# A fourth split-weight buffer from the w_o product onward, placed in the idle half of BH and BL, with a deeper split look-ahead

A Trainium2 kernel in raw Bass, reviewed for correctness before it was run.

## The reference

~~~python
import jax, jax.numpy as jnp
from jax import lax
import numpy as np
import math
D_MODEL = 2048
BATCH = 1
SEQ = 256
DEPTH = 1
ROPE_THETA = 500000.0
NORM_EPS = 1e-6
BLOCK = 128
MAX_POS_OFFSET = 1024
MLA_HEADS = D_MODEL // 128
MLA_NOPE = 128
MLA_ROPE = 64
MLA_V = 128
MLA_QK = MLA_NOPE + MLA_ROPE
MLA_KV_RANK = D_MODEL // 4
MLA_WIDTH = MLA_HEADS * MLA_V
DIL_GROUPS = ((128, 1), (512, 4), (2048, 16))
DIL_N_GROUPS = 3
DIL_HEADS = D_MODEL // 256
DIL_HEAD_DIM = 128
DIL_ROT = DIL_HEAD_DIM // 4
DIL_WIDTH = DIL_HEADS * DIL_HEAD_DIM
DIL_QKV = 3 * DIL_N_GROUPS * DIL_WIDTH
IN_SIZES = (MLA_HEADS * MLA_QK, MLA_KV_RANK + MLA_ROPE, MLA_WIDTH, DIL_QKV, DIL_WIDTH, D_MODEL, D_MODEL)
IN_SPLITS = (3072, 3648, 5696, 14912, 15936, 17984)
IN_TOTAL = 20032
def rms_norm(x, g):
    xf = x.astype(jnp.float32)
    y = xf * lax.rsqrt(jnp.mean(jnp.square(xf), axis=-1, keepdims=True) + NORM_EPS)
    return (y * g.astype(jnp.float32)).astype(x.dtype)
def rotary(x, positions):
    r = x.shape[-1]
    inv_freq = 1.0 / (ROPE_THETA ** (jnp.arange(0, r, 2, dtype=jnp.float32) / r))
    ang = positions.astype(jnp.float32)[:, :, None, None] * inv_freq
    cos, sin = jnp.cos(ang), jnp.sin(ang)
    xf = x.astype(jnp.float32)
    x1, x2 = xf[..., : r // 2], xf[..., r // 2:]
    return jnp.concatenate([x1 * cos - x2 * sin, x2 * cos + x1 * sin], axis=-1).astype(x.dtype)
def partial_rotary(x, positions):
    return jnp.concatenate([rotary(x[..., :DIL_ROT], positions), x[..., DIL_ROT:]], axis=-1)
def causal_dense_attention(q, k, v):
    B, S, H, Dk = q.shape
    n_blk = S // BLOCK
    scale = Dk ** -0.5
    qb = jnp.moveaxis(q.reshape(B, n_blk, BLOCK, H, Dk), 1, 0)
    k_pos = jnp.arange(S)
    def one_block(args):
        q_blk, blk = args
        s = jnp.einsum('bqhd,bkhd->bhqk', q_blk, k, preferred_element_type=jnp.float32) * scale
        q_pos = blk * BLOCK + jnp.arange(BLOCK)
        s = jnp.where(k_pos[None, :] <= q_pos[:, None], s, -jnp.inf)
        p = jax.nn.softmax(s, axis=-1)
        return jnp.einsum('bhqk,bkhd->bqhd', p.astype(v.dtype), v)
    out = lax.map(one_block, (qb, jnp.arange(n_blk)))
    return jnp.moveaxis(out, 0, 1).reshape(B, S, H, v.shape[-1])
def dilated_group_attention(q, k, v, window, dilation):
    B, S, H, D = q.shape
    n_steps = window // dilation
    span = dilation * BLOCK
    s_pad = -(-S // span) * span
    n_blk = s_pad // span
    def to_blocks(t):
        t = jnp.pad(t, ((0, 0), (0, s_pad - S), (0, 0), (0, 0)))
        t = jnp.swapaxes(t.reshape(B, s_pad // dilation, dilation, H, D), 1, 2)
        return t.reshape(B, dilation, n_blk, BLOCK, H, D)
    def with_prev(t):
        prev = jnp.pad(t[:, :, :-1], ((0, 0), (0, 0), (1, 0), (0, 0), (0, 0), (0, 0)))
        return jnp.concatenate([prev, t], axis=3)
    qb = to_blocks(q)
    kb = with_prev(to_blocks(k))
    vb = with_prev(to_blocks(v))
    s = jnp.einsum('brnqhd,brnkhd->brnhqk', qb, kb, preferred_element_type=jnp.float32) * (D ** -0.5)
    q_idx = BLOCK + jnp.arange(BLOCK)[:, None]
    k_idx = jnp.arange(2 * BLOCK)[None, :]
    rel = q_idx - k_idx
    band = (rel >= 0) & (rel <= n_steps)
    has_prev = (jnp.arange(n_blk) > 0)[:, None, None] | (k_idx >= BLOCK)[None]
    valid = band[None] & has_prev
    s = jnp.where(valid[None, None, :, None], s, -jnp.inf)
    m = jnp.max(s, axis=-1, keepdims=True)
    e = jnp.exp(s - m)
    l = jnp.sum(e, axis=-1, keepdims=True)
    o = jnp.einsum('brnhqk,brnkhd->brnqhd', (e / l).astype(v.dtype), vb)
    lse = jnp.swapaxes((m + jnp.log(l))[..., 0], 3, 4)
    def from_blocks(t):
        t = t.reshape((B, dilation, s_pad // dilation) + t.shape[4:])
        t = jnp.swapaxes(t, 1, 2)
        return t.reshape((B, s_pad) + t.shape[3:])[:, :S]
    return from_blocks(o), from_blocks(lse)
def mla_branch(q_all, kv_a, positions, g_kv, w_kv_b):
    B, S, _ = q_all.shape
    q = q_all.reshape(B, S, MLA_HEADS, MLA_QK)
    q = jnp.concatenate([q[..., :MLA_NOPE], rotary(q[..., MLA_NOPE:], positions)], axis=-1)
    c_kv = rms_norm(kv_a[..., :MLA_KV_RANK], g_kv)
    k_pe = rotary(kv_a[..., MLA_KV_RANK:][:, :, None, :], positions)
    kv = jnp.einsum('bsr,rhe->bshe', c_kv, w_kv_b.reshape(MLA_KV_RANK, MLA_HEADS, MLA_NOPE + MLA_V))
    k = jnp.concatenate([kv[..., :MLA_NOPE], jnp.broadcast_to(k_pe, (B, S, MLA_HEADS, MLA_ROPE))], axis=-1)
    v = kv[..., MLA_NOPE:]
    return causal_dense_attention(q, k, v).reshape(B, S, MLA_WIDTH)
def dilated_branch(qkv, positions):
    B, S, _ = qkv.shape
    qkv = qkv.reshape(B, S, 3, DIL_N_GROUPS * DIL_HEADS, DIL_HEAD_DIM)
    q = partial_rotary(qkv[:, :, 0], positions).reshape(B, S, DIL_N_GROUPS, DIL_HEADS, DIL_HEAD_DIM)
    k = partial_rotary(qkv[:, :, 1], positions).reshape(B, S, DIL_N_GROUPS, DIL_HEADS, DIL_HEAD_DIM)
    v = qkv[:, :, 2].reshape(B, S, DIL_N_GROUPS, DIL_HEADS, DIL_HEAD_DIM)
    outs, lses = [], []
    for g, (window, dilation) in enumerate(DIL_GROUPS):
        o, lse = dilated_group_attention(q[:, :, g], k[:, :, g], v[:, :, g], window, dilation)
        outs.append(o)
        lses.append(lse)
    wts = jax.nn.softmax(jnp.stack(lses, axis=0), axis=0)
    o = jnp.sum(wts[..., None] * jnp.stack(outs, axis=0).astype(jnp.float32), axis=0)
    return o.astype(qkv.dtype).reshape(B, S, DIL_WIDTH)
def first_inputs(seed: int = 0) -> dict:
    key = jax.random.key(seed)
    ks = jax.random.split(key, 16)
    def nrm(k, shape, fan_in):
        return jax.random.normal(k, shape, jnp.float32) * (fan_in ** -0.5)
    x = jax.random.normal(ks[0], (BATCH, SEQ, D_MODEL), jnp.float32)
    c = jax.random.normal(ks[1], (BATCH, D_MODEL), jnp.float32)
    offset = jax.random.randint(ks[2], (BATCH, 1), 0, MAX_POS_OFFSET, dtype=jnp.int32)
    positions = jnp.arange(SEQ, dtype=jnp.int32)[None, :] + offset
    w_ada = nrm(ks[3], (DEPTH, D_MODEL, 3 * D_MODEL), D_MODEL)
    b_ada = 0.02 * jax.random.normal(ks[4], (DEPTH, 3 * D_MODEL), jnp.float32)
    g_pre = 1.0 + 0.02 * jax.random.normal(ks[5], (DEPTH, D_MODEL), jnp.float32)
    g_post = 1.0 + 0.02 * jax.random.normal(ks[6], (DEPTH, D_MODEL), jnp.float32)
    w_in = nrm(ks[7], (DEPTH, D_MODEL, IN_TOTAL), D_MODEL)
    g_kv = 1.0 + 0.02 * jax.random.normal(ks[8], (DEPTH, MLA_KV_RANK), jnp.float32)
    w_kv_b = nrm(ks[9], (DEPTH, MLA_KV_RANK, MLA_HEADS * (MLA_NOPE + MLA_V)), MLA_KV_RANK)
    w_mla_proj = nrm(ks[10], (DEPTH, MLA_WIDTH, D_MODEL), MLA_WIDTH)
    w_dil_proj = nrm(ks[11], (DEPTH, DIL_WIDTH, D_MODEL), DIL_WIDTH)
    w_o = nrm(ks[12], (DEPTH, D_MODEL, D_MODEL), D_MODEL)
    return {'x': x, 'c': c, 'positions': positions, 'w_ada': w_ada, 'b_ada': b_ada,
            'g_pre': g_pre, 'g_post': g_post, 'w_in': w_in, 'g_kv': g_kv, 'w_kv_b': w_kv_b,
            'w_mla_proj': w_mla_proj, 'w_dil_proj': w_dil_proj, 'w_o': w_o}
def first_block(x, c, positions, w_ada, b_ada, g_pre, g_post, w_in, g_kv, w_kv_b,
              w_mla_proj, w_dil_proj, w_o):
    for layer in range(DEPTH):
        mod = jnp.einsum('bd,de->be', jax.nn.silu(c), w_ada[layer]) + b_ada[layer]
        shift, scale, gate = jnp.split(mod, 3, axis=-1)
        h = rms_norm(x, g_pre[layer]) * (1.0 + scale[:, None, :]) + shift[:, None, :]
        proj = jnp.einsum('bsd,de->bse', h, w_in[layer])
        q_mla, kv_a, z_mla, qkv_dil, z_dil, gl_mla, gl_dil = jnp.split(proj, IN_SPLITS, axis=-1)
        a = mla_branch(q_mla, kv_a, positions, g_kv[layer], w_kv_b[layer]) * jax.nn.silu(z_mla)
        y_mla = jnp.einsum('bse,ed->bsd', a, w_mla_proj[layer])
        bb = dilated_branch(qkv_dil, positions) * jax.nn.silu(z_dil)
        y_dil = jnp.einsum('bse,ed->bsd', bb, w_dil_proj[layer])
        merged = jax.nn.sigmoid(gl_mla) * y_mla + jax.nn.sigmoid(gl_dil) * y_dil
        out = jnp.einsum('bsd,de->bse', merged, w_o[layer])
        x = x + gate[:, None, :] * rms_norm(out, g_post[layer])
    return x
DEPTH_2 = 2
N_A_LAYERS = DEPTH_2 // 2
N_B_LAYERS = DEPTH_2 - N_A_LAYERS
HEAD_DIM = 128
N_HEADS = D_MODEL // HEAD_DIM
N_KV_A = 4
GROUP_A = N_HEADS // N_KV_A
IDX_HEADS = 16
IDX_DIM = 64
INDEX_TOPK = 256
PLE_DIM = 256
ROPE_THETA_2 = 10000.0
A_BLOCK = 64
B_BLOCK = 128
LN_EPS = 1e-5
DN_ALPHA = (2 * DEPTH_2) ** 0.25
DN_BETA = (8 * DEPTH_2) ** -0.25
ATTN_W = N_HEADS * HEAD_DIM
KV_W_A = N_KV_A * HEAD_DIM
A_SPLITS = (ATTN_W, KV_W_A, KV_W_A, ATTN_W, IDX_HEADS * IDX_DIM, IDX_HEADS, IDX_DIM)
A_IN_WIDTH = sum(A_SPLITS)
NEG_BIG = -1e30
def _split(h, sizes):
    idx, acc = [], 0
    for s in sizes[:-1]:
        acc += s
        idx.append(acc)
    return jnp.split(h, idx, axis=-1)
def _layer_norm(x, g, b):
    xf = x.astype(jnp.float32)
    mu = jnp.mean(xf, axis=-1, keepdims=True)
    var = jnp.mean(jnp.square(xf - mu), axis=-1, keepdims=True)
    y = (xf - mu) * lax.rsqrt(var + LN_EPS) * g.astype(jnp.float32) + b.astype(jnp.float32)
    return y.astype(x.dtype)
def _rope(x, pos):
    half = x.shape[-1] // 2
    inv = ROPE_THETA_2 ** (-jnp.arange(half, dtype=jnp.float32) / half)
    ang = pos.astype(jnp.float32)[..., None] * inv
    cos = jnp.cos(ang)[:, :, None, :]
    sin = jnp.sin(ang)[:, :, None, :]
    xf = x.astype(jnp.float32)
    x1, x2 = xf[..., :half], xf[..., half:]
    return jnp.concatenate([x1 * cos - x2 * sin, x2 * cos + x1 * sin], axis=-1).astype(x.dtype)
def _to_blocks(a, blk):
    b, s = a.shape[0], a.shape[1]
    return a.reshape(b, s // blk, blk, *a.shape[2:]).swapaxes(0, 1)
def _dsa_mixer(x, pos, w_in, w_out):
    B, S, _ = x.shape
    h = x @ w_in
    q, k, v, g, qi, wi, ki = _split(h, A_SPLITS)
    q = _rope(q.reshape(B, S, N_HEADS, HEAD_DIM), pos)
    k = _rope(k.reshape(B, S, N_KV_A, HEAD_DIM), pos)
    v = v.reshape(B, S, N_KV_A, HEAD_DIM)
    qi = _rope(qi.reshape(B, S, IDX_HEADS, IDX_DIM), pos)
    ki = _rope(ki.reshape(B, S, 1, IDX_DIM), pos)[:, :, 0]
    wi = wi.astype(jnp.float32) * (IDX_HEADS ** -0.5 * IDX_DIM ** -0.5)
    k_top = min(INDEX_TOPK, S // 4)
    n_blk = S // A_BLOCK
    key_pos = jnp.arange(S)
    scale = HEAD_DIM ** -0.5
    def block(args):
        i, qb, qib, wib = args
        t = i * A_BLOCK + jnp.arange(A_BLOCK)
        dots = jnp.einsum('bqhd,bsd->bqhs', qib, ki, preferred_element_type=jnp.float32)
        score = jnp.einsum('bqhs,bqh->bqs', jax.nn.relu(dots), wib)
        causal = key_pos[None, :] <= t[:, None]
        score = jnp.where(causal[None], score, NEG_BIG)
        _, sel = lax.top_k(score, k_top)
        valid = sel <= t[None, :, None]
        ks = jax.vmap(lambda kb, ib: kb[ib])(k, sel)
        vs = jax.vmap(lambda vb, ib: vb[ib])(v, sel)
        qg = qb.reshape(B, A_BLOCK, N_KV_A, GROUP_A, HEAD_DIM)
        s = jnp.einsum('bqgrd,bqkgd->bqgrk', qg, ks, preferred_element_type=jnp.float32) * scale
        s = jnp.where(valid[:, :, None, None, :], s, -jnp.inf)
        pr = jax.nn.softmax(s, axis=-1).astype(vs.dtype)
        o = jnp.einsum('bqgrk,bqkgd->bqgrd', pr, vs)
        return o.reshape(B, A_BLOCK, ATTN_W)
    o = lax.map(block, (jnp.arange(n_blk), _to_blocks(q, A_BLOCK),
                        _to_blocks(qi, A_BLOCK), _to_blocks(wi, A_BLOCK)))
    o = o.swapaxes(0, 1).reshape(B, S, ATTN_W)
    return (o * jax.nn.silu(g)) @ w_out
def _stick_breaking_mixer(x, k, v, w_q, w_out):
    B, S, _ = x.shape
    q, g = _split(x @ w_q, (ATTN_W, ATTN_W))
    q = q.reshape(B, S, N_HEADS, HEAD_DIM)
    n_blk = S // B_BLOCK
    key_pos = jnp.arange(S)
    scale = HEAD_DIM ** -0.5
    def block(args):
        i, qb = args
        t = i * B_BLOCK + jnp.arange(B_BLOCK)
        z = jnp.einsum('bqhd,bshd->bhqs', qb, k, preferred_element_type=jnp.float32) * scale
        strict = (key_pos[None, :] < t[:, None])[None, None]
        log_keep = jnp.where(strict, jax.nn.log_sigmoid(-z), 0.0)
        between = lax.cumsum(log_keep, axis=3, reverse=True) - log_keep
        a = jnp.where(strict, jnp.exp(jax.nn.log_sigmoid(z) + between), 0.0)
        o = jnp.einsum('bhqs,bshd->bqhd', a.astype(v.dtype), v)
        return o.reshape(B, B_BLOCK, ATTN_W)
    o = lax.map(block, (jnp.arange(n_blk), _to_blocks(q, B_BLOCK)))
    o = o.swapaxes(0, 1).reshape(B, S, ATTN_W)
    return (o * jax.nn.silu(g)) @ w_out
def second_inputs(seed: int = 0) -> dict:
    key = jax.random.key(seed)
    ks = jax.random.split(key, 14)
    f32 = jnp.float32
    d_in = D_MODEL ** -0.5
    x = jax.random.normal(ks[0], (BATCH, SEQ, D_MODEL), f32)
    p = jax.random.normal(ks[1], (DEPTH_2, BATCH, SEQ, PLE_DIM), f32)
    offs = jax.random.randint(ks[2], (BATCH, 1), 0, 4096, dtype=jnp.int32)
    positions = (offs + jnp.arange(SEQ, dtype=jnp.int32)[None, :]).astype(jnp.int32)
    w_in_a = jax.random.normal(ks[3], (N_A_LAYERS, D_MODEL, A_IN_WIDTH), f32) * d_in
    w_out_a = jax.random.normal(ks[4], (N_A_LAYERS, ATTN_W, D_MODEL), f32) * (ATTN_W ** -0.5 * DN_BETA)
    w_q_b = jax.random.normal(ks[5], (N_B_LAYERS, D_MODEL, 2 * ATTN_W), f32) * d_in
    w_kv_b = jax.random.normal(ks[6], (D_MODEL, 2 * ATTN_W), f32) * d_in
    w_out_b = jax.random.normal(ks[7], (N_B_LAYERS, ATTN_W, D_MODEL), f32) * (ATTN_W ** -0.5 * DN_BETA)
    ln_g = 1.0 + 0.02 * jax.random.normal(ks[8], (DEPTH_2, D_MODEL), f32)
    ln_b = 0.02 * jax.random.normal(ks[9], (DEPTH_2, D_MODEL), f32)
    w_ple = jax.random.normal(ks[10], (DEPTH_2, PLE_DIM, D_MODEL), f32) * PLE_DIM ** -0.5
    w_ple_gate = jax.random.normal(ks[11], (DEPTH_2, D_MODEL, D_MODEL), f32) * d_in
    return {"x": x, "p": p, "positions": positions,
            "w_in_a": w_in_a, "w_out_a": w_out_a,
            "w_q_b": w_q_b, "w_kv_b": w_kv_b, "w_out_b": w_out_b,
            "ln_g": ln_g, "ln_b": ln_b, "w_ple": w_ple, "w_ple_gate": w_ple_gate}
def second_block(x, p, positions, w_in_a, w_out_a, w_q_b, w_kv_b, w_out_b,
              ln_g, ln_b, w_ple, w_ple_gate):
    B, S, _ = x.shape
    k_b = None
    v_b = None
    for i in range(DEPTH_2):
        if i < N_A_LAYERS:
            y = _dsa_mixer(x, positions, w_in_a[i], w_out_a[i])
        else:
            j = i - N_A_LAYERS
            y = _stick_breaking_mixer(x, k_b, v_b, w_q_b[j], w_out_b[j])
        x = _layer_norm(DN_ALPHA * x + y, ln_g[i], ln_b[i])
        x = x + (p[i] @ w_ple[i]) * jax.nn.sigmoid(x @ w_ple_gate[i])
        if i == N_A_LAYERS - 1:
            kb, vb = _split(x @ w_kv_b, (ATTN_W, ATTN_W))
            k_b = kb.reshape(B, S, N_HEADS, HEAD_DIM)
            v_b = vb.reshape(B, S, N_HEADS, HEAD_DIM)
    return x
def setup_inputs(seed=0):
    out = dict(first_inputs(seed))
    for name, value in second_inputs(seed + 1).items():
        if name != "x":
            out[name + "_2"] = value
    return out
def reference(
    x, c, positions, w_ada, b_ada, g_pre, g_post, w_in, g_kv, w_kv_b, w_mla_proj, w_dil_proj,
    w_o, p_2, positions_2, w_in_a_2, w_out_a_2, w_q_b_2, w_kv_b_2, w_out_b_2, ln_g_2, ln_b_2,
    w_ple_2, w_ple_gate_2,
):
    x = first_block(
        x, c, positions, w_ada, b_ada, g_pre, g_post, w_in, g_kv, w_kv_b, w_mla_proj,
        w_dil_proj, w_o,
    )
    return second_block(
        x, p_2, positions_2, w_in_a_2, w_out_a_2, w_q_b_2, w_kv_b_2, w_out_b_2, ln_g_2, ln_b_2,
        w_ple_2, w_ple_gate_2,
    )
_drawn_inputs = setup_inputs
def setup_inputs(seed=0):
    import zlib
    import numpy as np
    out = dict(_drawn_inputs(seed))
    spreads = {}
    factors = {'g_pre': 4.191, 'g_post': 5.315, 'g_kv': 8.0}
    for name, (base, spread) in spreads.items():
        noise = np.random.default_rng([zlib.crc32(name.encode()), seed]).standard_normal(out[name].shape)
        drawn = base * np.exp(spread * noise) if base else spread * noise
        out[name] = __import__('jax').numpy.asarray(drawn.astype(out[name].dtype))
    for name, factor in factors.items():
        out[name] = (out[name] * factor).astype(out[name].dtype)
    return out
~~~

## The kernel before

This version passed the check below.

Parts that the change does not touch are left out, as marked.

~~~python
from contextlib import ExitStack
from collections import deque
import numpy as np
import concourse.bass as bass
from concourse import mybir
F32 = mybir.dt.float32
F32R = mybir.dt.float32r
I32 = mybir.dt.int32
ALU = mybir.AluOpType
ACT = mybir.ActivationFunctionType
AX = mybir.AxisListType.X
T = 256
D = 2048
KT = D // 128
NEG = -1e30
EPS = 1e-6
LN_EPS = 1e-5
ALPHA = 4 ** 0.25
INV_2PI = float(np.float32(1.0 / (2.0 * np.pi)))
MAGIC = 12582912.0
PI_A = 6.28125
PI_B = float(np.float32(np.round((2.0 * np.pi - PI_A) * 2.0 ** 22) / 2.0 ** 22))
PI_C = float(np.float32(2.0 * np.pi - PI_A - PI_B))
NRAW = 5
MORE = 6
NSPL = 3
AHEAD = NSPL - 1
SLACK = 0.2
BACKLOG = 2.0
STEPS = 3
R_MLA = (0, 32)
R_DIL = (32, 16)
R_A = (48, 64)
R_IDX = (112, 32)
NFREQ = 144
def inverse_frequencies():
    f = np.float32
    def first(r):
        e = np.arange(0, r, 2, dtype=f) / f(r)
        return (f(1.0) / np.power(f(500000.0), e)).astype(f)
    def second(half):
        e = -np.arange(half, dtype=f) / f(half)
        return np.power(f(10000.0), e).astype(f)
    return np.concatenate([first(64), first(32), second(64), second(32)])[None, :].astype(f)
def mask_table():
    q = np.arange(T)[:, None]
    k = np.arange(T)[None, :]
    rel = q - k
    causal = rel >= 0
    kinds = [causal, causal & (rel <= 128), causal & (rel % 4 == 0), causal & (rel % 16 == 0), rel > 0]
    m = np.stack([np.where(v, 0.0, NEG).astype(np.float32) for v in kinds], axis=0)
    return np.ascontiguousarray(np.concatenate([m[:, 0:128, 0:128], m[:, 128:, :]], axis=2).transpose(1, 0, 2))
Q0, KV0, ZM0, DQ0, ZD0, GM0, GD0 = 0, 3072, 3648, 5696, 14912, 15936, 17984
GATE0 = 10
STARTED = (2, 0, 3, 1, 4, 5, 6, 7, 8, 9, GATE0)
RESIDENT = (0, 1)
PARTIAL = (9, 2, 3, 4, 5, GATE0, 6, 7, 8)
WHOLE = frozenset([0, 1, *range(12, 22, 2), *range(24, 66, 4)])
GROUPS = ((0, 2), (2, 4), (4, 8), (8, 12))
SOURCES = {"w_in": ("w_in", 0), "w_ada": ("w_ada", 0), "w_kv_b": ("w_kv_b", 0), "w_mla": ("w_mla_proj", 0),
           "w_dil": ("w_dil_proj", 0), "w_o": ("w_o", 0), "w_a": ("w_in_a_2", 0), "w_oa": ("w_out_a_2", 0),
           "w_qb": ("w_q_b_2", 0), "w_kvb": ("w_kv_b_2", None), "w_ob": ("w_out_b_2", 0),
           "w_ple0": ("w_ple_2", 0), "w_ple1": ("w_ple_2", 1), "w_pg0": ("w_ple_gate_2", 0),
           "w_pg1": ("w_ple_gate_2", 1)}
def weight_plan():
    plan = []
    def plan_chunk(w, c0, n, nkt, k0=0):
        for k in range(k0, k0 + nkt, 2):
            plan.append(("w", w, c0, n, k))
    def plan_gemm(seq):
        for w, c0, n, nkt in seq:
# ... lines 72 to 84 left out
    def modulation(j):
        return [("ada", "w_ada", base + 128 * j, 512, k) for k in (0, 8) for base in (2048, 0)]
    plan += modulation(0) + modulation(1)
    for g, (lo, hi) in enumerate(GROUPS):
        nlo, nhi = (GROUPS + ((12, 16),))[g + 1]
        later = sum((modulation(j) for j in range(nlo, nhi)), [])
        slots = [("w", "w_in", opened[n][1], 512, k) for n in STARTED for k in range(lo, hi, 2)]
        for n, slot in enumerate(slots):
            plan.append(slot)
            plan += later[n * len(later) // (len(slots) - 2):(n + 1) * len(later) // (len(slots) - 2)]
    for w, c0, cols, nkt in seq[:3]:
        plan_chunk(w, c0, cols, 4, 12)
# ... lines 97 to 101 left out
    gate_slots = [("gate", "w_ada", 4096 + 512 * c, 512, k) for c in range(4) for k in range(0, KT, 2)]
    for w, c0, nkt in (("w_in", GM0, KT), ("w_in", GD0, KT), ("w_mla", 0, KT), ("w_dil", 0, 8), ("w_o", 0, KT)):
        for c in range(4):
            for k in range(0, nkt, 2):
                plan.append(("w", w, c0 + 512 * c, 512, k))
                if (gate_slots and (c0 == GD0 or (c0 == GM0 and (c == 3 or (c == 2 and k >= 8))) or w == "w_mla")
                        and k % 4 == 2):
                    plan.append(gate_slots.pop(0))
    plan_gemm([("w_a", 5120, 384, KT), ("w_a", 5504, 384, KT), ("w_a", 5888, 336, KT), ("w_a", 2048, 512, KT),
               ("w_a", 2560, 512, KT)])
# ... lines 112 to 129 left out
    plan_gemm(ple_seq(1))
    return plan
def packed_weights(inputs):
    parts = []
    for kind, w, c0, cols, k in weight_plan():
        name, layer = SOURCES[w]
        a = np.asarray(inputs[name])
        a = a if layer is None else a[layer]
        if kind == "ada":
            parts.append(a[k * 128:k * 128 + 1024, c0:c0 + 128].T.reshape(-1))
# ... lines 140 to 142 left out
class Engine:
# ... lines 144 to 153 left out
    def wait(self, *tokens):
        for t in tokens:
            if t is None:
                continue
            if isinstance(t, list):
# ... lines 159 to 175 left out
def due_at(tokens):
    at = 0.0
    for t in tokens:
        if t is not None:
            at = max(at, due_at(t) if isinstance(t, list) else Engine.due.get((t[0].name, t[1]), 0.0))
    return at
AFTER_QUICK = "quick"
# ... lines 183 to 186 left out
def first_and_second_block(nc, i, out):
    ctx = ExitStack()
    with ctx:
        def sem(name):
            return ctx.enter_context(nc.semaphore(name))
        def sb(name, shape, dt=F32, stack=ctx):
            return stack.enter_context(nc.sbuf_tensor(name, shape, dt))
        Engine.due.clear()
        PE = Engine(nc.tensor, sem("s_pe"), lag=0.3)
        AC = Engine(nc.scalar, sem("s_act"), 0.18, 0.85e-3, 0.1)
        VE = Engine(nc.vector, sem("s_dve"), 0.14, 1.05e-3, 0.1)
        GP = Engine(nc.gpsimd, sem("s_pool"), 0.2, 3.4e-3, 0.1)
        SP = Engine(nc.sync, sem("s_sp"))
# ... lines 200 to 205 left out
        G = [Bank(ctx.enter_context(nc.psum_tensor(f"G{n}", [128, 512], F32))) for n in range(4)]
        A = [Bank(ctx.enter_context(nc.psum_tensor(f"A{n}", [128, 512], F32))) for n in range(4)]
        raw = [sb(f"raw{n}", [128, 1024]) for n in range(NRAW)]
        whi = [sb(f"whi{n}", [128, 1024], F32R) for n in range(NSPL)]
        wlo = [sb(f"wlo{n}", [128, 1024], F32R) for n in range(NSPL)]
        raw_sem = [sem(f"raw_sem{n}") for n in range(NRAW + MORE)]
        XH = sb("XH", [128, KT, T], F32R)
        XL = sb("XL", [128, KT, T], F32R)
        FT = sb("FT", [128, KT, T])
        ident = sb("ident", [128, 128])
        ones = sb("ones", [128, 128])
        masks = sb("masks", [128, 4, 384])
        cosT = sb("cosT", [128, 2, NFREQ])
        sinT = sb("sinT", [128, 2, NFREQ])
        small = sb("small", [128, 64])
        nat = [sb(f"nat{n}", [128, 2, 512]) for n in range(2)]
        plan = weight_plan()
        place = [0]
        for kind, w, c0, cols, k in plan:
            place.append(place[-1] + 256 * cols)
        N = len(plan)
        n_open = next(n for n in range(N) if plan[n][4] == 12 and plan[n][0] == "w")
        home, before, uses = [], [], []
        held = {}
        for n in range(N):
            b = n % (NRAW + MORE) if n < n_open else n % NRAW
            home.append(b)
            before.append(held.get(b, (None, 0))[0])
            uses.append(held.get(b, (None, 0))[1] + 1)
            held[b] = (n, uses[n])
        def in_raw(n):
            return raw[home[n]]
        wslots = [n for n in range(N) if plan[n][0] == "w"]
        order = {n: k for k, n in enumerate(wslots)}
        loaded = [None] * N
        raw_free = [None] * N
        split_done = [None] * len(wslots)
        mm_done = [None] * len(wslots)
        state = {"dma": 0, "split": 0, "use": 0}
        def emit_loads():
            while state["dma"] < N:
                n = state["dma"]
                kind, w, c0, cols, k = plan[n]
                if before[n] is not None:
                    if raw_free[before[n]] is None:
                        return
                    SP.wait(raw_free[before[n]])
                done = (raw_sem[home[n]], 16 * uses[n])
                src = i["weights"][place[n]:place[n + 1]].rearrange("(p n) -> p n", p=128)
                nc.sync.dma_start(in_raw(n)[:, 0:2 * cols], src).then_inc(done[0], 16)
                loaded[n] = done
                SP.busy(cols / 340.0)
                Engine.due[(done[0].name, done[1])] = SP.at + 2.0
                state["dma"] += 1
        ada = {}
        def emit_modulation(n):
            kind, w, c0, cols, k = plan[n]
            f = c0 // 128
            r = in_raw(n)[:, :]
            VE.wait(loaded[n], ada["c"][k // 8], ada.get(("t", f)))
            t = VE.mark(nc.vector.tensor_tensor_reduce(
                r, r, ada["cs"][:, 128 * k:128 * k + 1024], 1.0,
                ada["b"][:, f:f + 1] if k == 0 else ada["half"][:, f:f + 1], ALU.mult, ALU.add,
                (ada["half"] if k == 0 else ada["mod"])[:, f:f + 1]))
            ada[("t", f)] = t
            raw_free[n] = [t]
        def emit_gate(n):
            kind, w, c0, cols, k = plan[n]
            VE.wait(loaded[n], ada.get("room"))
            a0 = c0 - 4096
            dst = ada["gate"][:, a0:a0 + 512]
            for kk in range(2):
                r = in_raw(n)[:, 512 * kk:512 * kk + 512]
                cc = csil[:, k + kk:k + kk + 1]
                if k + kk == 0:
                    t = VE.mark(nc.vector.tensor_scalar(dst, r, cc, None, ALU.mult))
                else:
                    VE.wait(ada[("t", c0)])
                    t = VE.mark(nc.vector.scalar_tensor_tensor(out=dst, in0=r, scalar=cc, in1=dst,
                                                               op0=ALU.mult, op1=ALU.add))
                ada[("t", c0)] = t
            raw_free[n] = [t]
            ada["gate_done"] = t
        def emit_splits(upto, most=10 ** 9):
            while state["split"] < min(N, most):
                n = state["split"]
                kind, w, c0, cols, k = plan[n]
                if loaded[n] is None:
                    return
                if kind == "ada":
                    emit_modulation(n)
                elif kind == "gate":
                    if "gate" not in ada:
                        return
                    emit_gate(n)
                else:
                    s = order[n]
                    if s > upto:
                        return
                    if s in WHOLE:
                        state["split"] += 1
                        continue
                    h, l = whi[s % NSPL], wlo[s % NSPL]
                    r = in_raw(n)
                    AC.wait(loaded[n], mm_done[s - NSPL] if s >= NSPL else None)
                    th = AC.mark(nc.scalar.activation(h[:, 0:2 * cols], r[:, 0:2 * cols], ACT.Copy))
                    VE.wait(th)
                    tl = VE.mark(nc.vector.tensor_tensor(l[:, 0:2 * cols], r[:, 0:2 * cols],
                                                         h[:, 0:2 * cols].bitcast(F32), ALU.subtract))
                    split_done[s] = tl
                    raw_free[n] = [tl]
                state["split"] += 1
                emit_loads()
        quick = deque()
        slow = deque()
        wants = {}
        def step(q):
            try:
                wants[id(q[0])] = next(q[0])
            except StopIteration:
                wants.pop(id(q[0]), None)
                q.popleft()
        def may_go(q):
            w = wants.get(id(q[0]))
            if w == AFTER_QUICK:
                return not quick
            return w is None or due_at(w) <= PE.at + SLACK
        def pump(n=1, only=None):
            for _ in range(n):
                q = only if only is not None else (quick or slow)
                if not q:
                    return
                step(q)
        def pump_ready():
            for _ in range(STEPS):
                if max(AC.at, VE.at) > PE.at + BACKLOG:
                    return
                for q in (quick, slow):
                    if q and may_go(q):
                        step(q)
                        break
                else:
                    return
        def drain(*queues):
            for q in queues:
                while q:
                    pump(1, q)
        def drain_all():
            while quick or slow:
                pump()
        gsel = [0]
        def next_pair():
            pair = [G[2 * gsel[0]], G[2 * gsel[0] + 1]]
            gsel[0] ^= 1
            return pair
        x_read = [None] * KT
        def gemm_slot(pair, cols, k0, nkt, xh, xl, ready, start=0, look=0):
            s = state["use"]
            n = wslots[s]
            assert plan[n][3] == cols and plan[n][4] == k0
            emit_splits(s + AHEAD)
            PE.wait(loaded[n] if s in WHOLE else split_done[s])
            for k in range(k0, min(k0 + 2 + look, nkt)):
                while ready[k] is None:
                    pump()
            for kk in range(2):
                k = k0 + kk
                PE.wait(whole_ready[k] if s in WHOLE else ready[k])
                for hf in range(2):
                    o = pair[hf].t[:, 0:cols]
                    if s in WHOLE:
                        ins = nc.tensor.matmul(o, FT[:, k, hf * 128:(hf + 1) * 128],
                                               in_raw(n)[:, kk * cols:(kk + 1) * cols],
                                               start=(k == start), stop=(k == nkt - 1))
                        continue
                    h = xh[:, k, hf * 128:(hf + 1) * 128]
                    l = xl[:, k, hf * 128:(hf + 1) * 128]
                    wh = whi[s % NSPL][:, kk * cols:(kk + 1) * cols]
                    wl = wlo[s % NSPL][:, kk * cols:(kk + 1) * cols]
                    nc.tensor.matmul(o, h, wh, start=(k == start), stop=False)
                    nc.tensor.matmul(o, h, wl, start=False, stop=False)
                    ins = nc.tensor.matmul(o, l, wh, start=False, stop=(k == nkt - 1))
            PE.busy(12 * (cols + 32) / 2400.0)
            t = PE.mark(ins)
            mm_done[s] = t
            if xh is XH:
                x_read[k0] = t
            if s in WHOLE:
                raw_free[n] = [t]
                emit_loads()
            state["use"] += 1
            pump_ready()
            return t
        def gemm(cols, nkt, xh, xl, ready, start=0, look=0, steps=None):
            pair = next_pair()
            PE.wait(pair[0].free, pair[1].free)
            for k0 in range(start, nkt, 2):
                if steps is not None:
                    next(steps, None)
                t = gemm_slot(pair, cols, k0, nkt, xh, xl, ready, start, look)
            return pair, t
        free = {}
        def act_copy(dst, src, waits, func=ACT.Copy, **kw):
            AC.wait(*waits)
            return AC.mark(nc.scalar.activation(dst, src, func, **kw))
        def to_nat(buf, pair, t, cols, key, func=ACT.Copy, acc=None, **kw):
            toks = []
            if acc is not None:
                for hf in range(2):
                    VE.wait(t, free.get(key))
                    toks.append(VE.mark(nc.vector.tensor_tensor(buf[:, hf, 0:cols], pair[hf].t[:, 0:cols],
                                                                acc[:, hf, :], ALU.add)))
                    pair[hf].free = [toks[-1]]
# ... lines 419 to 444 left out
        def transposes(bank, srcs, waits):
            PE.wait(bank.free, *waits)
            for n, a in enumerate(srcs):
                ins = nc.tensor.transpose(bank.t[0:a.shape[1], 128 * n:128 * n + 128], a, ident[:, :])
            PE.busy(0.11 * len(srcs))
            return PE.mark(ins)
        def split_out(dh, dl, src, bank, t, waits):
            th = act_copy(dh, src, [t, *waits])
            VE.wait(th)
            tl = VE.mark(nc.vector.tensor_tensor(dl, src, dh.bitcast(F32), ALU.subtract))
            if bank is not None:
                bank.free = [tl]
            return tl
# ... lines 458 to 461 left out
        p0 = ExitStack()
        kept = sb("kept", [128, len(PARTIAL), 2, 512], F32, p0)
        raw += [sb(f"raw{NRAW + n}", [128, 1024], F32, p0) for n in range(MORE)]
        posi = sb("posi", [128, 4], I32, p0)
        posf = sb("posf", [128, 4], F32, p0)
        part = [kept[:, n] for n in range(len(PARTIAL))]
        sqx = dil[:, 0:4096].rearrange("p (k t) -> p k t", k=KT)
        cs = dil[:, 4096:6144]
# ... lines 470 to 506 left out
        t_ss = PE.mark(ins)
        emit_splits(-1, 4)
        VE.wait(t_ss)
        t = VE.mark(nc.vector.tensor_scalar(rst, G[3].t[:, 0:T], 1.0 / D, EPS, ALU.mult, ALU.add))
        G[3].free = [t]
        t = act_copy(rst, rst, [t], ACT.Sqrt)
        emit_splits(-1, 6)
        VE.wait(t)
        t_r = VE.mark(nc.vector.reciprocal(rst, rst))
# ... lines 516 to 578 left out
        aside = rotary_tables()
        emit_splits(-1)
        operand_rows(*GROUPS[0])
        sums = [(g, n) for g in range(len(GROUPS)) for n in STARTED if n not in RESIDENT]
        pair_of = {gn: A[2 * (x % 2):2 * (x % 2) + 2] for x, gn in enumerate(sums)}
        for g, (lo, hi) in enumerate(GROUPS):
            for n in STARTED:
                if n == STARTED[-1]:
# ... lines 587 to 608 left out
                if g == 2:
                    next(aside, None)
            if g == 1:
                t_csil, d_id, d_mask = later_loads()
# ... lines 613 to 624 left out
        def head_steps(dst, srcs, key, waits, done, banks):
            for n in range(0, len(srcs), 4):
                b = banks[(n // 4) % len(banks)]
                if n:
                    yield b.free
                m = min(4, len(srcs) - n)
                t = transposes(b, srcs[n:n + m], waits)
                src = b.t[:, 0:128 * m]
# ... lines 633 to 660 left out
        def all_scores(scores, waits, release):
            PE.wait(A[0].free, A[1].free, A[3].free, *waits)
            toks = []
            for qb in range(2):
                for h in range(4):
                    bk, o, _ = score_place(qb, h)
                    ps = scores(h, slice(qb * 128, qb * 128 + 128), 128 * (qb + 1))
                    for n, (l, r) in enumerate(ps):
                        ins = nc.tensor.matmul(bk.t[:, o:o + 128 * (qb + 1)], l, r, start=(n == 0),
                                               stop=(n == len(ps) - 1))
                    PE.busy(0.23 * (qb + 1) * len(ps))
                    if (qb, h) in ((0, 3), (1, 1), (1, 3)):
                        toks.append(PE.mark(ins))
# ... lines 674 to 699 left out
        def attention(scores, v, scale, mask, gate, tile0, waits, release, buf):
# ... lines 701 to 703 left out
            yield toks
            for n, (qb, h) in enumerate([(a, b) for a in range(2) for b in range(4)]):
                nk = 128 * (qb + 1)
                bk, o, so = score_place(qb, h)
                VE.wait(toks[0 if qb == 0 else 1 + h // 2], free.get("S"), d_mask, *waits)
                t = VE.mark(nc.vector.tensor_tensor_reduce(S[:, so:so + nk], bk.t[:, o:o + nk], mask(qb, nk),
                                                           1.0, -3e38, ALU.add, ALU.max, st[:, n:n + 1]))
                bk.free = [t]
                if h == 3:
                    m = slice(8 + 4 * qb, 12 + 4 * qb)
                    VE.wait(t)
                    tn = VE.mark(nc.vector.tensor_scalar(st[:, m], st[:, 4 * qb:4 * qb + 4], -scale, None, ALU.mult))
                    AC.wait(tn)
                    for hh in range(4):
                        _, _, so = score_place(qb, hh)
                        x = 4 * qb + hh
                        te = AC.mark(nc.scalar.activation(S[:, so:so + nk], S[:, so:so + nk], ACT.Exp,
                                                          bias=st[:, 8 + x:9 + x], scale=scale,
                                                          accum_out=st[:, 16 + x:17 + x]))
            VE.wait(te)
            tr = VE.mark(nc.vector.reciprocal(st[:, 24:32], st[:, 16:24]))
            yield [te]
            to, t_tr = yield from weighted_values(S, PT, v, te, release)
            on = S[:, 0:1024].rearrange("p (q n) -> p q n", q=2)
            VE.wait(to, tr, t_tr, *waits)
            for qb in range(2):
                for h in range(4):
                    n = 4 * qb + h
                    t = VE.mark(nc.vector.scalar_tensor_tensor(
                        out=on[:, qb, h * 128:(h + 1) * 128], in0=A[qb].t[:, h * 128:(h + 1) * 128],
                        scalar=st[:, 24 + n:25 + n], in1=gate(h, qb), op0=ALU.mult, op1=ALU.mult))
                A[qb].free = [t]
            release.append(t)
            yield [t, *A[2].free, *A[3].free]
            put_heads(on, t, tile0)
        p0.close()
        BH = sb("BH", [128, 8, T], F32R, pd)
        BL = sb("BL", [128, 8, T], F32R, pd)
        dqT = dil[:, 0:3072].rearrange("p (g h t) -> p g h t", g=3, h=4)
        dkT = dil[:, 3072:6144].rearrange("p (g h t) -> p g h t", g=3, h=4)
        dV = dil[:, 6144:9216].rearrange("p (g q n) -> p g q n", g=3, q=2)
        p1 = ExitStack()
        mqT = sb("mqT", [128, 6, T], F32, p1)
        mkT = sb("mkT", [128, 4, T], F32, p1)
        mV = sb("mV", [128, 2, 512], F32, p1)
        mG = [sb(f"mG{n}", [128, 2, 512], F32, p1) for n in range(2)]
        rbuf[0] = [sb(f"ra{n}", [128, 128], F32, p1) for n in range(2)]
        rbuf[1] = [sb(f"rb{n}", [128, 128], F32, p1) for n in range(2)]
        S_ = sb("S_", [128, 1536], F32, p1)
        PT_ = sb("PT_", [128, 1536], F32, p1)
        st_ = sb("st_", [128, 32], F32, p1)
        CH = sb("CH", [128, 4, T], F32R, p1)
        CL = sb("CL", [128, 4, T], F32R, p1)
        kz = sb("kz", [128, 2, T], F32, p1)
        dG = mG[1]
        gk = PT_[:, 0:512]
        nsel = [0]
        nat_free = [None, None]
        nat_busy = [False, False]
        def nat_done(n, tokens):
            nat_free[n] = tokens
            nat_busy[n] = False
        def next_nat():
            nsel[0] = (nsel[0] + 1) % 2
            while nat_busy[nsel[0]]:
                pump()
            nat_busy[nsel[0]] = True
            free["nat"] = nat_free[nsel[0]]
            return nat[nsel[0]], nsel[0]
        def nat_chunk(pair, t, cols, acc=None):
            b, n = next_nat()
            return b, n, to_nat(b, pair, t, cols, "nat", acc=acc)
        def heads4(b, hf):
# ... lines 777 to 802 left out
        def dil_task(u, waits, release):
# ... lines 804 to 807 left out
            for h in range(4):
# ... lines 809 to 865 left out
                dil_left.remove(k)
                bt_tok[k] = [split_out(BH[:, k, :], BL[:, k, :], A[2].t[:, 0:256], A[2], tt_, part_read)]
        def dil_unit(u, rel_prev, start=None):
            release = []
            free["dil"] = list(rel_prev)
            def next_chunk(n):
                if start:
# ... lines 873 to 875 left out
                    return pair, t, None
                if start is not None and n in PARTIAL:
                    return (*gemm(512, KT, XH, XL, ready, start=12), part[PARTIAL.index(n)])
                return (*gemm(512, KT, XH, XL, ready), None)
            for g in range(3):
                for side, nm in enumerate("qk"):
                    key = f"d{nm}{g}"
                    pair, t, acc = next_chunk(3 * g + side)
                    b, n, toks = nat_chunk(pair, t, 512, acc)
                    if acc is not None:
                        part_read.extend(toks)
                    free[key] = list(rel_prev)
                    quick.append(qk_task(b, n, toks, (dqT, dkT)[side][:, g], R_DIL, key))
                pair, t, acc = next_chunk(3 * g + 2)
                ready_tok[f"dV{g}"] = to_nat(dV[:, g], pair, t, 512, "dil", acc=acc)
                if acc is not None:
                    part_read.extend(ready_tok[f"dV{g}"])
                if start is not None and g == 0:
                    latent_chunks()
            pair, t, acc = next_chunk(9)
            free["dG"] = mrel[1] + part_read
            if acc is None:
                ready_tok["dG"] = to_nat(dG, pair, t, 512, "dG", ACT.Silu)
            else:
# ... lines 900 to 997 left out
        def mla_quad(m):
            pair, t = gemm(512, KT, XH, XL, ready, start=0 if m else 12)
            while m in (1, 3) and 2 * m + 1 in dil_left:
                pump()
            free["mG"] = mrel[m % 2] + rel
# ... lines 1003 to 1009 left out
            for p in range(2):
                pair, t = gemm(384, KT, XH, XL, ready)
                b, n, toks = nat_chunk(pair, t, 384)
                if p == 0 and m in (1, 3):
                    drain_all()
                quick.append(mq_task(p, b, n, toks, rp))
# ... lines 1016 to 1031 left out
        GL = [dil[:, 4096 * n:4096 * n + 4096].rearrange("p (q n) -> p q n", q=2) for n in range(2)]
# ... lines 1033 to 1049 left out
        GG = sb("GG", [128, D], F32, px)
# ... lines 1051 to 1075 left out
        def behind(steps, count):
            yield
            for _ in range(count):
                next(steps)
                yield
        def rows_to_x(r, lo=0, hi=KT):
# ... lines 1082 to 1097 left out
        for c in range(4):
            pair, t = gemm(512, KT, XH, XL, ready, steps=steps)
            for hf in range(2):
                dst = GL[0][:, hf, 512 * c:512 * c + 512]
                VE.wait(t, *gl_t[0][c])
                tk = VE.mark(nc.vector.tensor_tensor(dst, pair[hf].t[:, :], dst, ALU.mult))
                pair[hf].free = [tk]
                gl_t[0][c][hf] = tk
        x_used = t
        quick.append(gate_task())
        def x_from_nat(src, c, toks, r):
            for k in range(4 * c, 4 * c + 4, 2):
                b = A[(k // 2) % 4]
                yield [*toks, *b.free]
                t = transposes(b, [src[:, hf, (k + j) * 128:(k + j + 1) * 128] for j in range(2) for hf in range(2)],
                               toks)
                tk = split_out(XH[:, k:k + 2, :], XL[:, k:k + 2, :], b.t[:, :].rearrange("p (k n) -> p k n", k=2),
                               b, t, [x_used])
                r[k] = r[k + 1] = tk
        bready = [bt_tok[k] for k in range(8)]
        nready = [None] * KT
        for c in range(4):
            pair, t = gemm(512, 8, BH, BL, bready)
            toks = []
            for hf in range(2):
                d0 = GL[0][:, hf, 512 * c:512 * c + 512]
                d1 = GL[1][:, hf, 512 * c:512 * c + 512]
                VE.wait(t, *gl_t[1][c])
                tk = VE.mark(nc.vector.tensor_tensor(d1, pair[hf].t[:, :], d1, ALU.mult))
                pair[hf].free = [tk]
                VE.wait(tk, gl_t[0][c][hf])
                toks.append(VE.mark(nc.vector.tensor_tensor(d0, d0, d1, ALU.add)))
            quick.append(x_from_nat(GL[0], c, toks, nready))
        b_used = t
        ready = nready
        OUTn = GL[1]
        ss = small[:, 0:8]
        for c in range(4):
            pair, t = gemm(512, KT, XH, XL, ready)
            for hf in range(2):
                dst = OUTn[:, hf, 512 * c:512 * c + 512]
                ts = act_copy(sq[:, :], pair[hf].t[:, :], [t, free.get("sq")], ACT.Square,
                              accum_out=small[:, 4 * hf + c:4 * hf + c + 1])
                free["sq"] = ts
                VE.wait(ts, *gl_t[1][c], toks[1], rest["GG"])
                tk = VE.mark(nc.vector.tensor_tensor(dst, pair[hf].t[:, :], GG[:, 512 * c:512 * c + 512], ALU.mult))
                pair[hf].free = [tk]
        x_used = t
        VE.wait(ts)
        for hf in range(2):
            t = VE.mark(nc.vector.tensor_reduce(small[:, 8 + hf:9 + hf], small[:, 4 * hf:4 * hf + 4], AX, ALU.add))
        tr_ = rstd(small[:, 18:20], small[:, 8:10], small[:, 20:22], D, EPS, [t])
        drain_all()
        VE.wait(tr_, rest["GG"], d_x2)
        nready = [None] * KT
        def x1_part(c):
            s = slice(512 * c, 512 * c + 512)
            return [VE.mark(nc.vector.scalar_tensor_tensor(
                out=Xn[:, hf, s], in0=OUTn[:, hf, s], scalar=small[:, 18 + hf:19 + hf], in1=Xn[:, hf, s],
                op0=ALU.mult, op1=ALU.add)) for hf in range(2)]
        def new_x(part_of, r):
            toks = part_of(0)
            later = part_of(1)
            yield
            for c in range(4):
                if c in (1, 2):
                    later = part_of(c + 1)
                yield from x_from_nat(Xn, c, toks, r)
                toks = later
        steps = new_x(x1_part, nready)
        next(steps)
        quick.append(steps)
        ready = nready
# ... lines 1171 to 1186 left out
        CP = sb("CP", [128, 3072], F32, p3)
        C2 = CP[:, 0:1536]
        PT2 = CP[:, 1536:3072]
        LB = CP[:, 0:D]
        PL = CP[:, D:3072].rearrange("p (q n) -> p q n", q=2)
# ... lines 1192 to 1195 left out
        LG = GG
# ... lines 1197 to 1208 left out
        def p_task():
            yield [d_pp]
            for layer in range(2):
                t = transposes(A[2], [p_sb[:, 2 * layer + hf, k * 128:(k + 1) * 128]
                                      for k in range(2) for hf in range(2)], [d_pp])
                tk = split_out(BH[:, 2 * layer:2 * layer + 2, :], BL[:, 2 * layer:2 * layer + 2, :],
                               A[2].t[:, :].rearrange("p (k n) -> p k n", k=2), A[2], t, [b_used])
                pready[layer] = [tk, tk]
# ... lines 1217 to 1250 left out
        def topk_task():
            yield AFTER_QUICK
            rfree = [None, None]
            for qb in range(2):
# ... lines 1255 to 1257 left out
                for g in range(0, 16, per):
# ... lines 1259 to 1267 left out
                    R = S2[:, 512 * m:512 * m + 512]
# ... lines 1269 to 1343 left out
        def layer_norm(layer, ready, steps):
            nonlocal x_used, ln_loaded
            st = small[:, 0:48].rearrange("p (h c s) -> p h c s", h=2, c=4)
            for c in range(4):
                if c == 0:
                    last_steps = rest_of_rows(steps)
                    pairs = [next_pair(), next_pair()]
                    for pair in pairs:
                        PE.wait(pair[0].free, pair[1].free)
                        for k0 in range(0, 12, 2):
                            if pair is pairs[0] and k0 < 8:
                                next(steps)
                            gemm_slot(pair, 512, k0, KT, XH, XL, ready)
                    for _ in last_steps:
# ... lines 1358 to 1397 left out
            def norm_part(c):
                s = slice(512 * c, 512 * c + 512)
                toks = [None, None]
                for hf in (1, 0):
                    d = Xn[:, hf, s]
                    if c and hf:
                        t = act_copy(d, d, [t_st], ACT.Identity, bias=small[:, 58 + hf:59 + hf],
                                     scale=small[:, 56 + hf:57 + hf])
# ... lines 1406 to 1414 left out
                ln_tok[c] = toks
                if c == 3 and layer == 0:
                    GP.wait(*toks)
                    ln_loaded[:] = [load(GP, "lg1", LG[:, :], i["ln_g_2"][1:2, :].to_broadcast([128, D]))]
                return toks
            steps = new_x(norm_part, r)
            next(steps)
            quick.append(steps)
            return r
        ln_tok = [None] * 4
        def ple(layer, ready, last):
            nonlocal x_used
            outs = []
            for c in range(4):
                pair, t = gemm(512, 2, BH[:, 2 * layer:2 * layer + 2, :], BL[:, 2 * layer:2 * layer + 2, :],
                               pready[layer])
                b = PL
                free["pl"] = [free.get("PT"), free.get("pl_used")]
                toks = to_nat(b, pair, t, 512, "pl")
                trail = None
                if not last and c == 3:
                    drain_all()
                    r = [None] * KT
# ... lines 1438 to 1463 left out
            def rest_of():
                for _ in range(2):
                    yield next(steps)
                yield from x_rows(3, tx)
                yield from steps
# ... lines 1469 to 1480 left out
        def stick(c, tg, rel):
# ... lines 1482 to 1487 left out
            tz = []
            for m, (bk, so, nh, nk, m0) in enumerate(((A[0], 0, 4, 128, 0), (A[1], 512, 2, 256, 128),
                                                      (A[3], 1024, 2, 256, 128))):
                VE.wait(toks[m], free.get("S"), d_strict)
# ... lines 1492 to 1562 left out
        SP.wait(*outs)
        assert state["use"] == len(wslots) and state["dma"] == N
        p3.close()
        px.close()
        pd.close()
_INS = ["x", "c", "positions", "b_ada", "g_post", "g_kv", "p_2", "positions_2", "ln_g_2", "ln_b_2"]
def kernel(**inputs):
# ... lines 1570 to 1582 left out
    for name, a in given.items():
        arrays[f"in_{name}"] = a
        aps[name] = nc.dram_tensor(f"in_{name}", a.shape, mybir.dt.from_np(a.dtype), kind="ExternalInput").ap()
    out = nc.dram_tensor("out_0", (1, T, D), F32, kind="ExternalOutput").ap()
# ... lines 1587 to 1590 left out
~~~

## The change

Each weight slot outside `WHOLE` is split into a high and a low float32r part, in a ring of three buffer pairs that runs two slots ahead of the matmuls. Once the w_dil product has consumed the dilated-branch operand, tiles 4 to 7 of BH and BL are no longer needed, so they become a fourth buffer pair. From two slots into w_o the ring has four places, and from the first w_o slot splitting runs three slots ahead. Tables give each slot its buffer and the previous holder of that buffer, and the first use of the new place waits for the last w_dil matmul.

~~~diff
--- before.py
+++ after.py
@@ -23,9 +23,9 @@
 PI_C = float(np.float32(2.0 * np.pi - PI_A - PI_B))
 NRAW = 5
 MORE = 6
 NSPL = 3
-AHEAD = NSPL - 1
+MORE_SPL = 1
 SLACK = 0.2
 BACKLOG = 2.0
 STEPS = 3
 R_MLA = (0, 32)
@@ -240,8 +240,17 @@
         loaded = [None] * N
         raw_free = [None] * N
         split_done = [None] * len(wslots)
         mm_done = [None] * len(wslots)
+        s_late = next(s for s, n in enumerate(wslots) if plan[n][1] == "w_o") + 2
+        split_home, split_before = [], []
+        for s in range(len(wslots)):
+            ring = NSPL if s < s_late else NSPL + MORE_SPL
+            split_home.append(s % ring)
+            held = [p for p in range(s) if split_home[p] == split_home[s]] if s < s_late + 2 * ring else [s - ring]
+            split_before.append(held[-1] if held else None)
+        def ahead(s):
+            return NSPL - 1 if s < s_late - 2 else NSPL + MORE_SPL - 1
         state = {"dma": 0, "split": 0, "use": 0}
         def emit_loads():
             while state["dma"] < N:
                 n = state["dma"]
@@ -285,8 +294,9 @@
                                                                op0=ALU.mult, op1=ALU.add))
                 ada[("t", c0)] = t
             raw_free[n] = [t]
             ada["gate_done"] = t
+        spare_free = []
         def emit_splits(upto, most=10 ** 9):
             while state["split"] < min(N, most):
                 n = state["split"]
                 kind, w, c0, cols, k = plan[n]
@@ -304,11 +314,12 @@
                         return
                     if s in WHOLE:
                         state["split"] += 1
                         continue
-                    h, l = whi[s % NSPL], wlo[s % NSPL]
+                    h, l = whi[split_home[s]], wlo[split_home[s]]
                     r = in_raw(n)
-                    AC.wait(loaded[n], mm_done[s - NSPL] if s >= NSPL else None)
+                    AC.wait(loaded[n], spare_free if split_before[s] is None and s >= s_late else
+                            mm_done[split_before[s]] if split_before[s] is not None else None)
                     th = AC.mark(nc.scalar.activation(h[:, 0:2 * cols], r[:, 0:2 * cols], ACT.Copy))
                     VE.wait(th)
                     tl = VE.mark(nc.vector.tensor_tensor(l[:, 0:2 * cols], r[:, 0:2 * cols],
                                                          h[:, 0:2 * cols].bitcast(F32), ALU.subtract))
@@ -362,9 +373,9 @@
         def gemm_slot(pair, cols, k0, nkt, xh, xl, ready, start=0, look=0):
             s = state["use"]
             n = wslots[s]
             assert plan[n][3] == cols and plan[n][4] == k0
-            emit_splits(s + AHEAD)
+            emit_splits(s + ahead(s))
             PE.wait(loaded[n] if s in WHOLE else split_done[s])
             for k in range(k0, min(k0 + 2 + look, nkt)):
                 while ready[k] is None:
                     pump()
@@ -379,10 +390,10 @@
                                                start=(k == start), stop=(k == nkt - 1))
                         continue
                     h = xh[:, k, hf * 128:(hf + 1) * 128]
                     l = xl[:, k, hf * 128:(hf + 1) * 128]
-                    wh = whi[s % NSPL][:, kk * cols:(kk + 1) * cols]
-                    wl = wlo[s % NSPL][:, kk * cols:(kk + 1) * cols]
+                    wh = whi[split_home[s]][:, kk * cols:(kk + 1) * cols]
+                    wl = wlo[split_home[s]][:, kk * cols:(kk + 1) * cols]
                     nc.tensor.matmul(o, h, wh, start=(k == start), stop=False)
                     nc.tensor.matmul(o, h, wl, start=False, stop=False)
                     ins = nc.tensor.matmul(o, l, wh, start=False, stop=(k == nkt - 1))
             PE.busy(12 * (cols + 32) / 2400.0)
@@ -738,8 +749,11 @@
             put_heads(on, t, tile0)
         p0.close()
         BH = sb("BH", [128, 8, T], F32R, pd)
         BL = sb("BL", [128, 8, T], F32R, pd)
+        for n in range(MORE_SPL):
+            for ring, spare in ((whi, BH), (wlo, BL)):
+                ring.append(spare[:, 4 + 4 * n:8 + 4 * n, :].rearrange("p k t -> p (k t)"))
         dqT = dil[:, 0:3072].rearrange("p (g h t) -> p g h t", g=3, h=4)
         dkT = dil[:, 3072:6144].rearrange("p (g h t) -> p g h t", g=3, h=4)
         dV = dil[:, 6144:9216].rearrange("p (g q n) -> p g q n", g=3, q=2)
         p1 = ExitStack()
@@ -1128,8 +1142,9 @@
                 VE.wait(tk, gl_t[0][c][hf])
                 toks.append(VE.mark(nc.vector.tensor_tensor(d0, d0, d1, ALU.add)))
             quick.append(x_from_nat(GL[0], c, toks, nready))
         b_used = t
+        spare_free.append(t)
         ready = nready
         OUTn = GL[1]
         ss = small[:, 0:8]
         for c in range(4):
~~~

## The check

The check is the build for the chip, then a run in the instruction-level simulator with its race detector on. The run must end, and the outputs must be finite and agree with the reference within bounds. The ways it can end:

A. it passes
B. a data race: two accesses to the same memory (SBUF, PSUM or DRAM) that nothing orders, a PSUM bank conflict among them
C. a semaphore race: a wait that different increments can meet, or an increment or clear that is not ordered with a wait and can change what the wait sees
D. deadlock or hang: instructions wait on each other for ever, whether the build finds the cycle, the simulator stops, or the run times out
E. NaN or inf turns up in an output or on the way
F. wrong values: finite, but they differ from the reference by more than the check allows
G. a read of memory that was never written or still holds another tile's data, or an access out of bounds
H. the build refuses the kernel: no space, an operand or instruction that the hardware rules do not allow, or a check of the builder such as low-precision accumulation
I. the chip stops the program with an error

## The review, before the run

**Riskiest: the handover from `s % 3` to `s % 4`.** A split that overwrites `whi[split_home[s]]` is protected only by `mm_done[split_before[s]]`. That entry is filled when the holder's matmuls are emitted in `gemm_slot`. If it is still None, the shown head of `Engine.wait` skips it (`if t is None: continue`) and no wait is emitted. So every split emitted at use `u` needs a holder of at most `u - 1`.

- Steady ring of three: the look-ahead is 2 and the holder is `s-3`, at most `u-1`. Safe.
- Steady ring of four: the look-ahead is 3 and the holder is `s-4`, at most `u-1`. Safe.
- At the seam, write L for `s_late` and W = L-2 for the first w_o slot. `ahead(W)` is already 3, so slots L and L+1 are both split before the matmuls of W. Their holders must be at most L-3, or be the new place.

Old-ring slots L-3, L-2 and L-1 hold places `L%3`, `(L+1)%3` and `(L+2)%3`. The requirement is met only if L is 2 or 3 modulo 12.

**Counting the "w" slots before w_o:**
- w_in outside the latent columns has 32 chunks of 512 and 8 of 384. At 8 slots each that is 320. The interleaved opening changes the order, not the count.
- The latent 576 columns need at least two chunks, because a slot of two k-tiles must fit 1024 columns. Two chunks give 16 slots. These plan lines are left out, so two is an inference.
- w_kv_b has 4096 columns and 4 k-tiles: 8 chunks of 2 slots, 16 in all. This is also inferred.
- w_mla has 32 slots. w_dil has 4 chunks of 4 slots, 16 in all.

The total gives W = 400 and L = 402, which is 6 modulo 12.

| slot | new place | previous holder | split emitted at use | `mm_done[holder]` then |
|---|---|---|---|---|
| 402 | 2 | 401 | 400 | None |
| 403 | 3 | none, `spare_free` | 400 | set |
| 404 | 0 | 399 | 401 | set |
| 405 | 1 | 400 | 402 | set |

Slot 402 is the hole. `split_before[402]` correctly says 401, but `emit_splits(403)` runs at the top of use 400, two uses before `mm_done[401]` can exist. ScalarE therefore waits only for slot 402's load and then writes `whi[2]`.

PE has yet to read that buffer for slot 401. VectorE's subtraction for slot 401, which also reads `h`, need not have finished either. VectorE's later write of `wlo[2]` for slot 402 has no wait on PE either. PE at use 401 waits on `split_done[401]`, which does not order its reads against the newer write. The engines run independent streams ordered only by semaphores (the Trainium skill, "Trainium Architecture — The Big Picture"), so the write and the reads are unordered. If PE happened to read late, slot 401 would multiply by slot 402's weights. The race detector should speak before any comparison of values.

**Checked and found safe:**
- First use of the spare: slot 403 is split at use 400, after `spare_free.append(t)`, and `t` is the last w_dil matmul, the last reader of BH and BL.
- Overlap with the PLE operand: `p_task` fills tiles 0 to 3 and the spare is tiles 4 to 7.
- Shape and dtype: 4 × 256 = 1024 contiguous float32r columns, equal to the other ring members. The views are appended long before place 3 is selected.
- Lifetime: BH and BL belong to `pd`, which closes at the end.
- Raw ring: five buffers cover a look-ahead of three. All 32 gate slots are placed by the end of w_mla, and `raw_free` is unchanged.
- WHOLE slots end at 64, far from the seam.
- Reusing the name `held` is harmless, since the raw-ring loop has finished.
- Numerics and PSUM bank use are unchanged, and the new waits form no cycle.

**Least trust:** `mm_done[split_before[s]]` for s = 402. The main doubt is the inferred slot count: three latent chunks would make L = 410, which is 2 modulo 12 and safe. At 192 columns each that would add slots for no gain.

A 10%, B 79%, C 1%, D 2%, E 1%, F 4%, G 1%, H 2%, I 0%

Forecast: B.

## The result

The version failed with a data race.

~~~text
RaceCondition: Single-core race (core 0)
WRITE(whi2) without proper synchronization with prior op WRITE(whi2) which is Activation instruction #676, but this WRITE is only synchronized with Activation instructions through #671.
Prior Instruction I-10676 : ACT Activation wait:S[s_pe]>=549 out=[dt.float32r@whi2_set:[[1024, 128], [1, 1024]]] in=[dt.float32@raw2_set:[[1024, 128], [1, 1024]], 0, 1, 0] func=ActivationFunctionType.Copy  update:S[s_act]++1
Current Instruction I-10702 : ACT Activation wait:S[raw_sem3]>=1376 out=[dt.float32r@whi2_set:[[1024, 128], [1, 1024]]] in=[dt.float32@raw3_set:[[1024, 128], [1, 1024]], 0, 1, 0] func=ActivationFunctionType.Copy  update:S[s_act]++1
~~~

## The repair

A later version passed the same check. Against the failing version:

~~~diff
--- before.py
+++ after.py
@@ -309,22 +309,30 @@
                         return
                     emit_gate(n)
                 else:
                     s = order[n]
                     if s > upto:
                         return
                     if s in WHOLE:
                         state["split"] += 1
                         continue
+                    prior = split_before[s]
+                    if prior is None and s >= s_late:
+                        released = spare_free[0]
+                    elif prior is not None:
+                        released = mm_done[prior]
+                        if released is None:
+                            return
+                    else:
+                        released = None
                     h, l = whi[split_home[s]], wlo[split_home[s]]
                     r = in_raw(n)
-                    AC.wait(loaded[n], spare_free if split_before[s] is None and s >= s_late else
-                            mm_done[split_before[s]] if split_before[s] is not None else None)
+                    AC.wait(loaded[n], released)
                     th = AC.mark(nc.scalar.activation(h[:, 0:2 * cols], r[:, 0:2 * cols], ACT.Copy))
                     VE.wait(th)
                     tl = VE.mark(nc.vector.tensor_tensor(l[:, 0:2 * cols], r[:, 0:2 * cols],
                                                          h[:, 0:2 * cols].bitcast(F32), ALU.subtract))
                     split_done[s] = tl
                     raw_free[n] = [tl]
                 state["split"] += 1
                 emit_loads()
         quick = deque()
~~~

## Why

**The fault.** It lies in three lines that do not fit together where the ring grows from three places to four.

- `s_late = ... + 2` picks the first slot that uses `s % 4`.
- `return NSPL - 1 if s < s_late - 2 else NSPL + MORE_SPL - 1` raises the look-ahead to 3 two uses earlier.
- `mm_done[split_before[s]] if split_before[s] is not None else None` reads a token that may not exist yet. `Engine.wait` skips None (`if t is None: continue`), so the protection vanishes without a word.

**Counting the slots from the message.** The current instruction waits for `S[raw_sem3]>=1376`. Each load adds 16, so this is the 86th use of raw3.

- The opening has 64 "ada" entries and 66 "w" entries, so `n_open` is 130.
- Below 130, raw3 takes every n with `n % 11 == 3`: 12 uses.
- From 130 on it takes every n with `n % 5 == 3`. The 74th of those is n = 498.
- Before entry 498 stand 64 "ada" and 32 "gate" entries, because all gate slots are placed by the end of w_mla. That leaves 402 "w" slots, so the current instruction is the split of slot 402.
- The prior instruction reads raw2, and 497 % 5 = 2, which fits slot 401.
- 401 % 3 = 2 and 402 % 4 = 2. Neighbouring slots share `whi[2]`, so `s_late` is 402 and w_o starts at slot 400.

**The order of events.**

1. At use 399 the look-ahead is 2, and slot 401 is split into `whi[2]`.
2. At use 400 the look-ahead is 3, and `emit_splits(403)` splits slots 402 and 403 before slot 400's matmuls are emitted.
3. `split_before[402]` is 401, but `mm_done[401]` is filled only at the end of use 401. It is None, and ScalarE gets no wait on PE.

With that wait ScalarE would have been ordered after slot 401's matmuls. Through `split_done[401]` it would also have been ordered after VectorE's subtraction and its own earlier write. Without it, its knowledge of its own completions ends at #671, and the write #676 is uncovered. The detector reported that write-write pair. By the code, no wait puts the new write after slot 401's subtraction or matmuls either.

**The repair.** The lines that cure it are `released = mm_done[prior]` with `if released is None: return`. The return comes before `state["split"] += 1`, so slot 402 is tried again later. At use 401 the token is still None. At use 402 it is set, and `emit_splits(405)` splits 402, 403, 404 and 405. Their holders are 401, the spare place, 399 and 400, all released by then. `split_done[402]` therefore exists before PE waits on it.

This is a real cure: the write now waits for the readers of the buffer. The cost is that slot 402 is split only at its own use, and slots 403 and 404 are held behind it.

`released = spare_free[0]` has nothing to do with the fault. At slot 403 the list already held the last w_dil token. It differs only in raising an error on an empty list. The remaining lines restate the old expression.

**Not settled.** The detector stopped at the first pair, so nothing shows what values the failing version would have produced. Moving `s_late` to a later value that is 2 or 3 modulo 12 would also align the two rings by the arithmetic; an earlier one would reach for the spare before `spare_free` is filled. Neither was run.

## On a chip

By the code it can do harm: ScalarE may overwrite `whi[2]`, and VectorE then `wlo[2]`, with slot 402's weights before PE has multiplied slot 401, which would give a wrong w_o product; nothing in the code would report it. The reported write-write pair is the lesser matter, since both writes come from one engine; the unordered reads by VectorE and PE are what can do the damage. This rests on the code and on the Trainium skill, "Trainium Architecture — The Big Picture", which says that engines run in parallel and synchronise only through semaphores; no chip run is shown.

## The review in hindsight

The review was right in letter and in cause. The deciding step was to set the use at which a split is emitted against the use at which its holder's token is filled: "`emit_splits(403)` runs at the top of use 400, two uses before `mm_done[401]` can exist." It had first noted that a None token produces no wait at all.

Its slot count rested on two inferences about lines left out, and it marked both. The semaphore value 1376 in the message leads to slot 402 independently, so the count held.

One narrow gap: it named PE's reads and VectorE's subtraction as the unordered parties, but not ScalarE's own earlier write of `whi[2]`, which is the pair the detector reported. All three lose their order through the same missing wait.

"If PE happened to read late" leaves the timing open, and no run shows it; the code shows the order of emission. ScalarE's write is emitted a whole slot before the matmuls that need the old bytes.

## What to carry to other kernels

When a ring changes size part-way through a run, write out the slots at the seam. For each, note its place, the previous holder, the step at which the refill is emitted and the step at which the holder's release token comes into being. A correct table of holders is not enough if the look-ahead emits the refill before that token exists. A wait helper that skips None turns "not yet released" into "no wait needed", so tell the two cases apart and hold the refill back in the first. Then check that the held refill is still emitted before its consumer waits on it, since the same helper would skip that None too.
